# A change to a kernel

A Trainium2 kernel in Tile for eight cores. Each change is traced through the code before it is run; then its result is given, and at the end why.

## The inputs

From the reference program:

~~~python
D_MODEL = 1024
BATCH = 1
SEQ = 512
DEPTH = 2
CHUNK = 64
N_MIXERS = 2
N_A_LAYERS = (DEPTH + 1) // 2
N_B_LAYERS = DEPTH // 2
EPS = 1e-6
NEG_INF = -1e30
GMLP_CHUNK = 128
GMLP_FFN = 6 * D_MODEL
GMLP_HALF = GMLP_FFN // 2
GMLP_GROUPS = 8
GMLP_GROUP_WIDTH = GMLP_HALF // GMLP_GROUPS
HEAD_DIM = 64
N_Q_HEADS = D_MODEL // HEAD_DIM
N_KV_HEADS = 4
Q_PER_KV = N_Q_HEADS // N_KV_HEADS
Q_WIDTH = N_Q_HEADS * HEAD_DIM
KV_WIDTH = N_KV_HEADS * HEAD_DIM
WINDOW = 128
WINDOW_CHUNKS = WINDOW // CHUNK
ROPE_THETA = 10000.0
PEER_HEADS = 8
PEER_KEYS = 128
PEER_EXPERTS = PEER_KEYS * PEER_KEYS
PEER_QUERY_DIM = 256
PEER_HALF = PEER_QUERY_DIM // 2
PEER_TOPK = 16
PEER_TOKEN_BLOCK = 128
kernel_name = "hybrid_gmlp_swa_sink_peer_stream"
_drawn_inputs = setup_float32
def setup_float32(seed: int = 0) -> dict:
    key = jax.random.key(0)
    ks = jax.random.split(key, 24)
    f32 = jnp.float32
    nrm = lambda k, shape, scale: jax.random.normal(k, shape, f32) * scale
    return {
        "x": nrm(ks[0], (BATCH, SEQ, D_MODEL), 1.0),
        "mix_norm_g": 1.0 + nrm(ks[1], (DEPTH, D_MODEL), 0.01),
        "ffn_norm_g": 1.0 + nrm(ks[2], (DEPTH, D_MODEL), 0.01),
        "gmlp_w_in": nrm(ks[3], (N_A_LAYERS, D_MODEL, GMLP_FFN), D_MODEL ** -0.5),
        "gmlp_b_in": nrm(ks[4], (N_A_LAYERS, GMLP_FFN), 0.01),
        "gmlp_ln_g": 1.0 + nrm(ks[5], (N_A_LAYERS, GMLP_HALF), 0.01),
        "gmlp_ln_b": nrm(ks[6], (N_A_LAYERS, GMLP_HALF), 0.01),
        "gmlp_w_s": nrm(ks[7], (N_A_LAYERS, GMLP_GROUPS, GMLP_CHUNK, GMLP_CHUNK), 0.5 * GMLP_CHUNK ** -0.5),
        "gmlp_b_s": 1.0 + nrm(ks[8], (N_A_LAYERS, GMLP_GROUPS, GMLP_CHUNK), 0.1),
        "gmlp_w_out": nrm(ks[9], (N_A_LAYERS, GMLP_HALF, D_MODEL), GMLP_HALF ** -0.5),
        "gmlp_b_out": nrm(ks[10], (N_A_LAYERS, D_MODEL), 0.01),
        "attn_w_qkv": nrm(ks[11], (N_B_LAYERS, D_MODEL, Q_WIDTH + 2 * KV_WIDTH), D_MODEL ** -0.5),
        "attn_b_qkv": nrm(ks[12], (N_B_LAYERS, Q_WIDTH + 2 * KV_WIDTH), 0.01),
        "attn_q_gain": 1.0 + nrm(ks[13], (N_B_LAYERS, HEAD_DIM), 0.01),
        "attn_k_gain": 1.0 + nrm(ks[14], (N_B_LAYERS, HEAD_DIM), 0.01),
        "attn_sinks": nrm(ks[15], (N_B_LAYERS, N_Q_HEADS), 0.5),
        "attn_w_o": nrm(ks[16], (N_B_LAYERS, Q_WIDTH, D_MODEL), Q_WIDTH ** -0.5),
        "attn_b_o": nrm(ks[17], (N_B_LAYERS, D_MODEL), 0.01),
        "peer_w_query": nrm(ks[18], (DEPTH, D_MODEL, PEER_HEADS * PEER_QUERY_DIM), D_MODEL ** -0.5),
        "peer_keys_1": nrm(ks[19], (DEPTH, PEER_KEYS, PEER_HALF), PEER_HALF ** -0.5),
        "peer_keys_2": nrm(ks[20], (DEPTH, PEER_KEYS, PEER_HALF), PEER_HALF ** -0.5),
        "peer_expert_u": nrm(ks[21], (DEPTH, PEER_EXPERTS, D_MODEL), D_MODEL ** -0.5),
        "peer_expert_v": nrm(ks[22], (DEPTH, PEER_EXPERTS, D_MODEL), PEER_HEADS ** -0.5),
    }
def setup_float32(seed=0):
    import zlib
    import numpy as np
    out = dict(_drawn_inputs(seed))
    spreads = {}
    factors = {'gmlp_ln_g': 4.025,
     'gmlp_ln_b': 4.073,
     'attn_b_qkv': 3.53,
     'attn_q_gain': 8.0,
     'attn_k_gain': 8.0,
     'attn_sinks': 8.0,
     'attn_b_o': 3.815}
    for name, (base, spread) in spreads.items():
        noise = np.random.default_rng([zlib.crc32(name.encode()), seed]).standard_normal(out[name].shape)
        drawn = base * np.exp(spread * noise) if base else spread * noise
        out[name] = __import__('jax').numpy.asarray(drawn.astype(out[name].dtype))
    for name, factor in factors.items():
        out[name] = (out[name] * factor).astype(out[name].dtype)
    return out
def setup_inputs():
    return {k: jnp.asarray(v).astype(jnp.bfloat16) for k, v in setup_float32(0).items()}
~~~

## The kernel

This version passes the check below. Parts that the changes do not touch are left out, as marked.

~~~python
import numpy as np
import concourse.bass as bass
from concourse import mybir
ALU = mybir.AluOpType
ACT = mybir.ActivationFunctionType
AX = mybir.AxisListType
F32 = mybir.dt.float32
BF = mybir.dt.bfloat16
F16 = mybir.dt.float16
I32 = mybir.dt.int32
GROUPS = [list(range(8))]
EIGHT = ("core_a", "core_b", "hbm")
# ... lines 13 to 22 left out
def _rope_tables():
    pos = np.arange(512, dtype=np.float64)
    inv = 1.0 / (10000.0 ** (np.arange(0, 64, 2, dtype=np.float64) / 64))
    ang = pos[:, None] * inv[None, :]
    c, s = np.cos(ang), np.sin(ang)
    return np.concatenate([c, c, -s, s], axis=1).astype(np.float32)
CANDS = [(a, b) for a in range(16) for b in range(16) if (a + 1) * (b + 1) <= 16]
def kernel(tc, ins, outs, dbg=None):
# ... lines 31 to 37 stand in the diff
    mask_d = nc.inline_tensor(mask_np, name="mask_tab")
# ... lines 39 to 45 stand in the diff
        _n = [0]
        ET = mybir.EngineType
        ms = tc.manual_schedule(engines={ET.PE, ET.SP, ET.Activation, ET.DVE})
        ms.__enter__()
        def ct(shape, dt, name):
            return cp.tile(shape, dt, name=name)
        KB = 1024
        OFF = dict(WQ=0, UT=32 * KB, V=64 * KB, G=96 * KB, A=128 * KB, X=144 * KB, H=152 * KB, Y=160 * KB)
        def bt(shape, dt, name, region, off=0):
            return bp.tile(shape, dt, name=name, offset=OFF[region] + off)
        def mm(name="mm"):
            _n[0] += 1
            return pp.tile([128, 512], F32, name=f"{name}{_n[0]}", tag="mm", bufs=6)
        def trp():
            _n[0] += 1
            return pp.tile([128, 1024], BF, name=f"tr{_n[0]}", tag="tr", bufs=2)
        V, S, G, T = nc.vector, nc.scalar, nc.gpsimd, nc.tensor
        SP, AQ = nc.sync, nc.scalar
        x_in = ins["x"][0]
        w_in = ins["gmlp_w_in"][0].rearrange("(k p) c -> p k c", p=128)
# ... lines 66 to 84 stand in the diff
        G.dma_start(out=vec[16:32, :], in_=vrow(ins["ffn_norm_g"]))
        G.dma_start(out=vec[32:40, :], in_=vrow(ins["gmlp_b_out"]))
        G.dma_start(out=vec[40:48, :], in_=vrow(ins["attn_b_o"]))
        G.dma_start(out=vec[51:54, :], in_=vrow(ins["gmlp_ln_g"]))
        G.dma_start(out=vec[54:57, :], in_=vrow(ins["gmlp_ln_b"]))
        G.dma_start(out=vec[48:51, :], in_=ins["gmlp_b_in"][0, bass.ds(pid * 384, 384)].rearrange("(k p) -> k p", p=128))
        bvB = ct([128, 384], BF, "bvB")
        SP.dma_start(out=bvB[:], in_=ins["gmlp_b_in"][0:1, bass.ds(pid * 384 + 3072, 384)].to_broadcast([128, 384]))
        SP.dma_start(out=wraw[:, :, 0:384], in_=w_in[:, :, bass.ds(pid * 384, 384)])
        xo = bt([64, K], BF, "xo", "UT", 30 * KB)
        SP.dma_start(out=xo[:], in_=x_in[bass.ds(pid * 64, 64), :])
        wsr = ct([128, 128], BF, "wsr")
        SP.dma_start(out=wsr[:], in_=ins["gmlp_w_s"][0, 0])
        bsB = ct([128, 128], BF, "bsB")
        SP.dma_start(out=bsB[:], in_=ins["gmlp_b_s"][0].to_broadcast([128, 128]))
        codeB = ct([128, 64], I32, "codeB")
        SP.dma_start(out=codeB[:], in_=code_d[:, :].to_broadcast([128, 64]))
        wout = bt([128, 3, K], BF, "wout", "G", 24 * KB)
        SP.dma_start(out=wout[:], in_=ins["gmlp_w_out"][0].rearrange("(k p) d -> p k d", p=128))
        ur_at = [
            [("X", 0), ("X", 4)] + [("G", 4 * i) for i in range(6)],
            [("X", 0), ("X", 4)] + [("UT", 16 + 4 * i) for i in range(4)] + [("X", 0), ("X", 4)],
        ]
        ud = [ins["peer_expert_u"][l].rearrange("(a p) d -> p a d", p=128) for l in range(2)]
        vd = [ins["peer_expert_v"][l].rearrange("(a p) d -> p a d", p=128) for l in range(2)]
        wqd = [ins["peer_w_query"][l].rearrange("(k p) c -> p k c", p=128) for l in range(2)]
        ur, wq, kraw, Vt = {}, {}, {}, {}
        def load_u(l, i):
            reg, o = ur_at[l][i]
            ur[l, i] = bt([128, 2, K], BF, f"ur{l}_{i}", reg, o * KB)
            SP.dma_start(out=ur[l, i][:], in_=ud[l][:, i * 2 : i * 2 + 2, :])
        def load_wq(l):
            wq[l] = bt([128, 8, 2048], BF, f"wq{l}", "WQ")
            for i in range(4):
                SP.dma_start(out=wq[l][:, i * 2 : i * 2 + 2, :], in_=wqd[l][:, i * 2 : i * 2 + 2, :])
            kraw[l] = ct([128, 2, 128], BF, f"kraw{l}")
            SP.dma_start(out=kraw[l][:, 0, :], in_=ins["peer_keys_1"][l])
            SP.dma_start(out=kraw[l][:, 1, :], in_=ins["peer_keys_2"][l])
        hold = ct([1, 8], BF, "hold")
        nhold = [0]
        def hold_on(ap):
            SP.dma_start(out=hold[0:1, nhold[0] : nhold[0] + 1], in_=ap)
            nhold[0] += 1
        def load_v(l, after):
            hold_on(after)
            Vt[l] = [bt([128, 4, K], BF, f"V{l}_{i}", "V", i * 8 * KB) for i in range(4)]
            for q4 in range(4):
                for i in range(2):
                    SP.dma_start(
                        out=Vt[l][q4][:, i * 2 : i * 2 + 2, :], in_=vd[l][:, q4 * 4 + i * 2 : q4 * 4 + i * 2 + 2, :]
# ... lines 135 to 146 stand in the diff
        V.memset(mhalf[:], -0.5)
        def rstd_act(out, in_, n):
            p = out.shape[0]
# ... lines 150 to 158 stand in the diff
        hg = [bt([128, 8, 128], F32, f"hg{i}", "UT", (8 + 4 * i) * KB) for i in range(2)]
        ss0 = ct([128, 4], F32, "ss0")
        junk = bt([128, K], BF, "junk", "A", 12 * KB)
        v = bt([128, 4, 384], F32, "v", "A", 0)
        st = ct([128, 2, 4], F32, "st")
        jf = [ct([128, 384], F32, f"jf{i}") for i in range(2)]
        def prep_x(tt):
            tp = trp()
            for dt in range(8):
# ... lines 168 to 173 stand in the diff
                V.tensor_tensor(
                    out=f[:, h], in0=tv3[:, h], in1=mixg[0][:, h].unsqueeze(2).to_broadcast([128, 4, 128]), op=ALU.mult
                )
                S.copy(xh[:, h, cs], f[:, h])
            for h in hs_:
                V.tensor_tensor(out=xl[:, h, cs], in0=f[:, h], in1=xh[:, h, cs], op=ALU.subtract)
            S.activation(junk[:], xs[:, tt, :], ACT.Square, accum_out=ss0[:, tt : tt + 1])
# ... lines 181 to 192 stand in the diff
                out=f[:], in0=vps[tt][:, 0:384], scalar=rs0[:, tt : tt + 1], in1=bvB[:], op0=ALU.mult, op1=ALU.add
            )
            S.activation(v[:, tt, :], f[:], ACT.Gelu_apprx_tanh, accum_out=st[:, 0, tt : tt + 1])
            S.activation(f[:], v[:, tt, :], ACT.Square, accum_out=st[:, 1, tt : tt + 1])
        prep_x(0)
# ... lines 198 to 202 left out
        rsB = bt([128, 512], F32, "rsB", "G", 30 * KB)
        mm_v(2)
        tp = trp()
        T.transpose(tp[:, 0:128], vec[:], ident[:])
        vecT = ct([128, 64], F32, "vecT")
        V.tensor_copy(vecT[:], tp[:, 0:64])
# ... lines 209 to 211 left out
        tp = trp()
        T.transpose(tp[:, 0:128], wsr[:], ident[:])
        wsT = ct([128, 128], BF, "wsT")
        V.tensor_copy(wsT[:], tp[:, 0:128])
        V.memset(wsT[64:128, 0:64], 0.0)
        xT_ = [ct([128, 8, 64], F32, f"xT{i}") for i in range(2)]
        xoT = xT_[1]
        tp = trp()
        for dt in range(8):
            T.transpose(tp[:, dt * 64 : (dt + 1) * 64], xo[:, dt * 128 : (dt + 1) * 128], ident[0:64, 0:64])
        V.tensor_tensor(
            out=xoT[:], in0=tp[:, 0:512].rearrange("p (k t) -> p k t", k=8),
            in1=bout.unsqueeze(2).to_broadcast([128, 8, 64]), op=ALU.add,
        )
        mm_v(3)
# ... lines 227 to 242 stand in the diff
            V.scalar_tensor_tensor(
                out=tcs[:, c3, :], in0=rwp[:, 0:128], scalar=lnb[:, c3 : c3 + 1], in1=bsB[:], op0=ALU.mult, op1=ALU.add
            )
        u = bt([128, 3, 512], F32, "u", "UT", 24 * KB)
# ... lines 247 to 253 left out
        yh = bt([128, 3, 4, 8, 16], BF, "yh", "H", 0)
        yl = bt([128, 3, 4, 8, 16], BF, "yl", "H", 3 * KB)
        ym = [bt([128, 512], F32, f"ym{i}", "A", (12 + 2 * i) * KB) for i in range(2)]
        ym.append(bt([128, 512], F32, "ym2", "A", 0))
        with tc.collective(replica_groups=GROUPS, shared_outs=[stR[:]], sems=1) as cc:
            (sm,) = cc.sems
            cc.remote_dma_broadcast_einops(
                stR[:], st[:].rearrange("p a b -> p (a b)"), remote_sem=sm, repeat="R p f -> S p R f"
            )
            cc.wait_inc(sm, 16, acquire=[stR[:]])
# ... lines 264 to 266 left out
        def mm_u(c3, dts):
            if c3 not in ups:
# ... lines 269 to 301 left out
        V.tensor_reduce(out=sp[:], in_=stR[:].rearrange("p r k -> p k r"), axis=AX.X, op=ALU.add)
        V.tensor_scalar(out=mu[:], in0=sp[:, 0:4], scalar1=1.0 / 3072, scalar2=None, op0=ALU.mult)
        V.tensor_tensor(out=m2[:], in0=mu[:], in1=mu[:], op=ALU.mult)
        V.scalar_tensor_tensor(out=var[:], in0=sp[:, 4:8], scalar=1.0 / 3072, in1=m2[:], op0=ALU.mult, op1=ALU.subtract)
        V.tensor_scalar(out=var[:], in0=var[:], scalar1=0.0, scalar2=1e-6, op0=ALU.max, op1=ALU.add)
        G.tensor_tensor(out=var[:], in0=var[:], in1=mhalf[:], op=ALU.pow)
# ... lines 308 to 358 left out
        def flip_pe(l, h, tag="tr"):
            i, a = h // 2, h % 2
            q = i // 2
            if (l, q) not in UT:
                UT[l, q] = bt([128, 4, 8, 128], BF, f"UT{l}_{q}", "UT", q * 8 * KB)
            tp = trp()[:] if tag == "tr" else mm("f")[:].bitcast(BF)
            for dt in range(8):
                T.transpose(tp[:, dt * 128 : (dt + 1) * 128], ur[l, i][:, a, dt * 128 : (dt + 1) * 128], ident[:])
            dst = UT[l, q][:, (i % 2) * 2 + a].rearrange("p k e -> p (k e)")
            return lambda eng: S.copy(dst, tp) if eng == "S" else V.tensor_copy(dst, tp)
        def flip(l, h, eng, tag="tr"):
            flip_pe(l, h, tag)(eng)
        keyT = [ct([128, 2, 128], BF, f"keyT{l}") for l in range(2)]
        def flip_keys(l):
            tp = trp()
            for i in range(2):
                T.transpose(tp[:, i * 128 : (i + 1) * 128], kraw[l][:, i, :], ident[:])
            V.tensor_copy(keyT[l][:].rearrange("p a n -> p (a n)"), tp[:, 0:256])
        def send_piece(cc, k, send, recv, nh_):
            pat = "R (S p) h d -> S (R p) h d" if nh_ == 2 else "R (S p) d -> S (R p) d"
            cc.remote_dma_broadcast_einops(recv[:], send[:], remote_sem=cc.sems[k], rearrange=pat)
            cc.wait_inc(cc.sems[k], 16, acquire=[recv[:]])
        def sum_pieces(recvs, js, nh_, xout, xin, dts=range(8)):
            acc = mm("acc")
            d0, n, m = dts[0], len(dts), len(js) * 16
            for q, recv in enumerate(recvs):
                for k in range(n):
                    o = acc[:, k * m + q * 16 : k * m + q * 16 + 16]
                    for i in range(nh_):
                        src = recv[:, i, k * 128 : (k + 1) * 128] if nh_ == 2 else recv[:, k * 128 : (k + 1) * 128]
                        T.matmul(o, lhsT=src, rhs=sel[:], start=(i == 0), stop=(i == nh_ - 1))
            ts = slice(js[0] * 16, js[0] * 16 + m)
            V.tensor_tensor(
# ... lines 392 to 426 stand in the diff
            xg = ct([128, 8, 64], F32, "xg")
            sq = ct([128, 8, 64], BF, "sq")
            rsb = ct([128, 64], F32, "rsb")
            hb = ct([128, 8, 64], F16, "hb")
            hl = ct([128, 8, 64], F16, "hl")
            class Norm:
                def __init__(self, xt, gain, ts, out, lo=None):
                    self.xt, self.gain, self.ts, self.out, self.lo = xt, gain, ts, out, lo
                    self.n = ts.stop - ts.start
                    self.p = None
                def square(self, dts=slice(0, 8)):
                    ts, k = self.ts, dts.stop - dts.start
                    S.activation(sq[:, dts, ts], self.xt[:, dts, ts], ACT.Square)
                    V.tensor_tensor(
                        out=xg[:, dts, ts], in0=self.xt[:, dts, ts],
                        in1=self.gain[:, dts].unsqueeze(2).to_broadcast([128, k, self.n]), op=ALU.mult,
                    )
                def total(self, dts=slice(0, 8)):
                    if self.p is None:
                        self.p = mm("ss")
                    for dt in range(dts.start, dts.stop):
                        T.matmul(self.p[:, 0 : self.n], lhsT=onesb[:], rhs=sq[:, dt, self.ts], start=(dt == 0), stop=(dt == 7))
                def scale(self, apply=True):
                    rstd_act(rsb[:, self.ts], self.p[:, 0 : self.n], 1024)
                    self.rb = rsb[:, self.ts].unsqueeze(1).to_broadcast([128, 8, self.n])
# ... lines 452 to 458 stand in the diff
                    V.tensor_tensor(out=self.lo[:, :, ts], in0=xg[:, :, ts], in1=self.out[:, :, ts], op=ALU.subtract)
            tA, tB = slice(0, 48), slice(48, 64)
            nA = Norm(xT_[0], ffng[0], tA, hb, hl)
            nB = Norm(xT_[0], ffng[0], tB, hb, hl)
            f1 = flip_pe(0, 1, "mm")
            f0("V")
            nA.square()
            f1("S")
            nA.total()
            f2 = flip_pe(0, 2)
# ... lines 469 to 475 stand in the diff
        nB.total()
        f5 = flip_pe(0, 5, "mm")
        nB.scale()
        f3("S")
        f4("V")
        fl = [(f5, "S"), (flip_pe(0, 6), "V"), (flip_pe(0, 7, "mm"), "S")]
        if dbg: nc.gpsimd.dma_start(out=dbg["x1"][:, :], in_=xT_[0][:].rearrange("p k t -> p (k t)"))
        tv = ct([128, 8, 16], F32, "tv")
        ti = ct([128, 8, 16], I32, "ti")
# ... lines 485 to 487 left out
        tci = ct([128, 2, 64], I32, "tci")
# ... lines 489 to 494 left out
        G.memset(cand[:], -3.0e38)
        NC = len(CANDS)
        def peer(l, after_send, s_fill, o_hook, finish, fr=()):
            split = l == 0
            qh = bt([128, 16, 64], F16, f"qh{l}", "G", 0)
            ql = bt([128, 16, 64], F16, f"ql{l}", "G", 2 * KB) if split else None
            sc = bt([128, 8, 128], F32, f"sc{l}", "G", 4 * KB)
# ... lines 502 to 505 left out
            with tc.collective(replica_groups=GROUPS, shared_outs=[hT[:]], sems=1) as cc:
                cc.remote_dma_broadcast_einops(
                    hT[:].rearrange("p r k t -> p r (k t)"), hb[:].rearrange("p k t -> p (k t)"),
                    remote_sem=cc.sems[0], repeat="R p f -> S p R f",
                )
                cc.wait_inc(cc.sems[0], 16, acquire=[hT[:]])
# ... lines 512 to 640 left out
            def one_hot(j, hb_):
                tb = j * 2 + hb_
                ts = slice(tb * 8, tb * 8 + 8)
# ... lines 644 to 661 left out
            def send_gate(cc, k, j):
                cc.remote_dma_broadcast_einops(
                    Gr[j][:].rearrange("p r t a -> p r (t a)"), Gs[j][:].rearrange("p s t a -> p s (t a)"),
                    remote_sem=cc.sems[k], rearrange="R p S f -> S p R f",
                )
                cc.wait_inc(cc.sems[k], 16, acquire=[Gr[j][:]])
# ... lines 668 to 673 left out
            with tc.collective(replica_groups=GROUPS, shared_outs=[t[:] for t in Gr[0:2]], sems=2) as cc:
# ... lines 675 to 697 left out
            with tc.collective(replica_groups=GROUPS, shared_outs=[t[:] for t in outs_], sems=8 + len(fr)) as cc:
# ... lines 699 to 718 left out
                for n, (j, cs, i) in enumerate(parts):
                    p = mm("O")
                    w = cs.stop - cs.start
                    for a in range(16):
# ... lines 723 to 726 left out
                        if i == 5 and a == 4:
                            finish(cc, 3, orecv[3])
                            o_hook(5)
                    dst = osend[i][:, cs] if j < 3 else osend[i][:]
                    (V.tensor_copy if n % 2 else S.copy)(dst, p[:, 0:w])
                    if j == 3 or cs.start:
                        send_piece(cc, i, osend[i], orecv[i], 1)
                    if cs.start == 0:
                        mids[j]()
                        o_hook(j)
                finish(cc, 4, orecv[4])
                o_hook(4)
                finish(cc, 5, orecv[5])
        wqkv = [bt([128, 5, 1536], BF, "wqkv0", "G", 0), bt([128, 3, 1536], BF, "wqkv1", "Y", 0)]
        wo = bt([128, 8, K], BF, "wo", "G", 16 * KB)
# ... lines 742 to 748 left out
        snk = ct([128, 16], BF, "snk")
        sinkB = ct([128, 2, 2, 2], F32, "sinkB")
        msink = ct([128, 8], F32, "msink")
        h16 = ct([128, 8, 64], F16, "h16")
# ... lines 753 to 759 stand in the diff
                G.memset(bq[:], 0.0)
                SP.dma_start(out=bq[0:1, :], in_=ins["attn_b_qkv"][:, :])
                for i in range(2):
                    SP.dma_start(out=rope[i * 64 : i * 64 + 64, :], in_=rope_d[bass.ds(pid * 64, 64), :])
                SP.dma_start(out=mcolB[:], in_=mask_d[bass.ds(pid, 1), 0:1].to_broadcast([128, 1]))
                SP.dma_start(out=gq[:, 0, :], in_=ins["attn_q_gain"][:, :].to_broadcast([128, 64]))
                SP.dma_start(out=gq[:, 1, :], in_=ins["attn_k_gain"][:, :].to_broadcast([128, 64]))
                SP.dma_start(out=snk[:], in_=ins["attn_sinks"][:, :].to_broadcast([128, 16]))
                SP.dma_start(out=wqkv[1][:], in_=wd[:, 5:8, :])
                for i in range(2, 6):
                    load_u(1, i)
            if k == 1:
                load_u(1, 0)
                load_u(1, 1)
                SP.dma_start(out=wqkv[0][:, 0:3, :], in_=wd[:, 0:3, :])
                SP.dma_start(out=wqkv[0][:, 3:5, :], in_=wd[:, 3:5, :])
                flip_keys(1)
            if k == 2:
                for g2 in range(2):
                    V.tensor_copy(
# ... lines 780 to 785 stand in the diff
                for i in range(2):
                    V.tensor_tensor(out=rt[:, i, 0, :], in0=rope[:, 0:64], in1=gq[:, i, :], op=ALU.mult)
                    V.tensor_tensor(out=rt[:, i, 1, 0:32], in0=rope[:, 64:96], in1=gq[:, i, 32:64], op=ALU.mult)
                    V.tensor_tensor(out=rt[:, i, 1, 32:64], in0=rope[:, 96:128], in1=gq[:, i, 0:32], op=ALU.mult)
                V.tensor_scalar(out=rtq[:], in0=rt[:, 0], scalar1=0.125, scalar2=None, op0=ALU.mult)
            if k == 3:
                aA.square()
            if k == 5:
                aA.total()
                aA.scale()
            if k == 4:
                for h in range(3):
                    fa.append(flip_pe(1, h, "mm"))
                fa[0]("V")
                fa[1]("S")
        def finish0(cc, i, recv):
            j, dts = [(0, range(8)), (1, range(8)), (2, range(8)), (3, range(4)), (3, range(4, 6)), (3, range(6, 8))][i]
            sum_pieces([recv], [j], 1, xT_[1], xT_[0], dts)
# ... lines 804 to 822 left out
        G.tensor_tensor(out=xb[:], in0=xT_[1][:], in1=bo.unsqueeze(2).to_broadcast([128, 8, 64]), op=ALU.add)
# ... lines 824 to 826 left out
        def proj(out, dt, c0, w):
            if dt < 8:
                T.matmul(out, lhsT=h16[:, dt, :], rhs=w_at(dt)[:, c0 : c0 + w], start=(dt == 0), stop=False)
            else:
                T.matmul(out, lhsT=first[:, 0:64], rhs=bq[:, c0 : c0 + w], start=False, stop=True)
# ... lines 832 to 837 left out
        kk = ct([128, 256], F16, "kk")
        vv = ct([128, 256], F16, "vv")
        kvr = [bt([64, 8, 256], F16, f"kvr{i}", "A", i * 4 * KB) for i in range(2)]
        wk = bt([128, 256], F32, "wk", "A", 8 * KB)
        wk2 = bt([128, 256], F32, "wk2", "A", 9 * KB)
# ... lines 843 to 845 left out
        wsk = bt([128, 256], F32, "wsk", "H", 2 * KB)
        q16 = bt([128, 512], F16, "q16", "H", 0)
        qf16 = bt([128, 512], F16, "qf16", "H", 1 * KB)
        hss = [ct([128, 8], F32, f"hss{i}") for i in range(2)]
        h3 = lambda ap: ap.rearrange("p (h d) -> p h d", d=64)
        def rope_sin(out, src, tab, pr, n):
            for lo, hi in ((0, 32), (32, 0)):
                V.tensor_tensor(
                    out=h3(out)[:, :, lo : lo + 32], in0=h3(src)[:, :, hi : hi + 32],
                    in1=tab[pr, lo : lo + 32].unsqueeze(1).to_broadcast([pr.stop - pr.start, n, 32]), op=ALU.mult,
                )
# ... lines 857 to 863 stand in the diff
                cc.wait_inc(cc.sems[i], 16, acquire=[kvr[i][:]])
            S.activation(wsk[pk, :], pk_[pk, 0:256], ACT.Square)
            rope_sin(wk2[pk, :], pk_[pk, 0:256], rt[:, 1, 1, :], pk, 4)
            S.copy(vv[0:64, :], pv_[0:64, 0:256])
            V.tensor_reduce(out=hk, in_=h3(wsk[pk, :]), axis=AX.X, op=ALU.add)
            rstd_act(hk, hk, 64)
# ... lines 870 to 877 stand in the diff
            send_kv(1, vv[0:64, :])
        hold_on(kvr[1][0:1, 7, 255:256].bitcast(BF))
        wd = ins["attn_w_o"][0].rearrange("(k p) d -> p k d", p=128)
        for i in range(4):
            SP.dma_start(out=wo[:, i * 2 : i * 2 + 2, :], in_=wd[:, i * 2 : i * 2 + 2, :])
        S.activation(wsq[:], pq[:], ACT.Square)
        S.copy(q16[:], pq[:])
        V.tensor_reduce(out=hss[0][:], in_=h3(wsq[:]), axis=AX.X, op=ALU.add)
        rstd_act(hss[0][:], hss[0][:], 64)
        rope_sin(wq2[:], q16[:], rtq[:, 1, :], aq, 8)
        V.tensor_tensor(out=h3(wq1[:]), in0=h3(q16[:]), in1=rtq[:, 0, :].unsqueeze(1).to_broadcast([128, 8, 64]), op=ALU.mult)
        V.tensor_tensor(out=wq1[:], in0=wq1[:], in1=wq2[:], op=ALU.add)
        kg = lambda ap: ap.rearrange("p (k g d) -> p k g d", k=2, g=4)
        V.tensor_tensor(
            out=qf16[:].rearrange("p (g k d) -> p k g d", g=4, k=2), in0=kg(wq1[:]),
            in1=hss[0][:].rearrange("p (k g) -> p k g", k=2).unsqueeze(3).to_broadcast([128, 2, 4, 64]), op=ALU.mult,
        )
# ... lines 895 to 902 stand in the diff
            for hg in range(2):
                T.transpose(tk16[:, hg * 64 : hg * 64 + 64], kk[ps_, hg * 128 : (hg + 1) * 128], ident16[ps_, ps_])
            V.tensor_copy(kT[:, :, c0 : c0 + 64], tk16[:, 0:128].rearrange("p (g t) -> p g t", g=2))
        qT = bt([128, 2, 4, 64], F16, "qT", "A", 14336)
        tq16 = trp()[:].bitcast(F16)
        flip_k(1, 0, mm("tk")[:].bitcast(F16))
# ... lines 909 to 918 stand in the diff
                    rows = slice(kv2 * 64, kv2 * 64 + 64)
                    g = hg * 2 + gp
                    T.matmul(
                        sps[kv2][:, g * 128 : (g + 1) * 128], lhsT=qT[rows, hg, gp * 2 : gp * 2 + 2, :].rearrange("p g t -> p (g t)"),
                        rhs=kT[rows, hg, :], start=False, stop=True, skip_group_check=True,
                    )
        nmx = ct([128, 8], F32, "nmx")
        se = ct([128, 8], F32, "se")
        den = ct([128, 8], F32, "den")
        pe = bt([128, 8, 128], F16, "pe", "H", 2 * KB)
        pn = bt([128, 8, 128], F16, "pn", "H", 4 * KB)
# ... lines 930 to 937 stand in the diff
            for g in range(b * 4, b * 4 + 4):
                S.activation(
# ... lines 940 to 947 stand in the diff
        def soft_scale(b):
            V.tensor_tensor(out=den[:, bs[b]], in0=den[:, bs[b]], in1=se[:, bs[b]], op=ALU.add)
            V.reciprocal(den[:, bs[b]], den[:, bs[b]])
            for g in range(b * 4, b * 4 + 4):
                V.tensor_scalar(out=pn[:, g, :], in0=pe[:, g, :], scalar1=den[:, g : g + 1], scalar2=None, op0=ALU.mult)
        op = mm("op")
        oT = bt([128, 8, 64], F16, "oT", "A", 13 * KB)
        xps = [mm("xp0"), mm("xp1")]
        kts = lambda kv2: [hg * 4 + kv2 * 2 + gp for hg in range(2) for gp in range(2)]
        tpps = {}
        def flip_p(b):
            tpp16 = tpps[b] = trp()[:].bitcast(F16)
            for g in range(4):
                T.transpose(tpp16[:, g * 128 : (g + 1) * 128], pn[:, b * 4 + g, :], ident16[:])
        def copy_p(b, cp):
            cp(pT[:, bs[b], :].rearrange("p g t -> p (g t)"), tpps[b][:, 0:512])
        def attend(b):
            for hg in range(2):
                for gp in range(2):
                    g = b * 4 + hg * 2 + gp
                    kt = hg * 4 + b * 2 + gp
                    c0 = (hg * 2 + b) * 64
                    for g2 in range(2):
                        T.matmul(
                            op[g2 * 64 : g2 * 64 + 64, kt * 64 : kt * 64 + 64], lhsT=vv[:, c0 : c0 + 64],
                            rhs=pT[:, g, g2 * 64 : g2 * 64 + 64], start=True, stop=True,
                        )
        def copy_o(b):
            o5 = oT[:].rearrange("p (h k g) t -> p h k g t", h=2, k=2)[:, :, b]
            S.copy(o5, op[:].rearrange("p (h k g t) -> p h k g t", h=2, k=2, g=2)[:, :, b])
        def out_proj(b, h):
            for dt in range(4):
                for i, kt in enumerate(kts(b)):
                    c0 = (h * 4 + dt) * 128
                    T.matmul(
                        xps[h][:, dt * 64 : (dt + 1) * 64], lhsT=wo[:, kt, c0 : c0 + 128], rhs=oT[:, kt, :],
# ... lines 984 to 1004 stand in the diff
            out_proj(1, h)
# ... lines 1006 to 1021 stand in the diff
        fr += [bt([16, 8, w], BF, f"fr{j}", "WQ", o * KB) for j, w, o in ((3, 512, 16), (4, 256, 24), (5, 256, 28))]
        fo = [bt([128, K], BF, f"fo{j}", "Y", j * 2 * KB) for j in range(4)]
        xtok = bt([128, K], F32, "xtok", "Y", 9 * KB)
# ... lines 1025 to 1032 stand in the diff
                G.tensor_copy(xpad[:, :, :, 0:16], xT_[0][:].rearrange("p k (j t) -> p k j t", j=4))
                for h in range(2):
                    p = mm("xt")
                    for i in range(4):
                        T.transpose(
                            p[:, i * 128 : (i + 1) * 128], xpad[:, h * 4 + i].rearrange("p j t -> p (j t)"), identf[:]
                        )
                    S.copy(xtok[:, h * 512 : h * 512 + 512], p[:])
        def finish1(cc, i, recv):
            js = slice(min(i, 3) * 32, min(i, 3) * 32 + 16)
            j = min(i, 3)
            cols = [slice(0, 512), slice(512, K)] if i < 3 else [[slice(0, 512)], [slice(512, 768)], [slice(768, K)]][i - 3]
            for cs in cols:
                acc = mm("acc")
                w = cs.stop - cs.start
                src = recv[:, cs] if i < 3 else recv[:]
                T.matmul(acc[:, 0:w], lhsT=sel8[:].rearrange("p r t -> p (r t)"), rhs=src, start=True, stop=True)
                V.tensor_tensor(out=fo[j][js, cs], in0=acc[js, 0:w], in1=xtok[js, cs], op=ALU.add)
            cs = slice(cols[0].start, cols[-1].stop)
            cc.remote_dma_broadcast_einops(fr[i][:], fo[j][js, cs], remote_sem=cc.sems[8 + i], repeat="R p f -> S p R f")
            cc.wait_inc(cc.sems[8 + i], 16, acquire=[fr[i][:]])
            nc.sync.dma_start(out=out_d[j][:, :, cs], in_=fr[i][:])
        peer(1, after_send1, s_fill1, lambda k: None, finish1, fr)
        ms.__exit__(None, None, None)
~~~

## The check

Each version is built for the chip and then run in the instruction-level simulator with its race detector on. The run must end, and the outputs must be finite and agree with the reference within bounds. A version can fail by a data race, a semaphore race, a deadlock, NaN or inf, wrong values, a read of memory that it has not written, or a refusal by the build. The simulator fills memory that was never written with NaN and refuses most reads of bytes that still belong to an earlier tile. Tile gives a tile its slot at its first write; tiles of one tag take their slots in the order in which the code first writes them, while other ready work may be reordered; a deadlock over slots is found when the kernel is built. The race detector takes semaphore waits and drains, with what follows from them, as order. Queue order serves between TensorE's matmuls and transposes, except in the row-tile case below; on another engine it does not order a compute instruction's write after an earlier compute instruction's read, whatever the distance. It also counts as data races, when nothing orders them, two engines on one PSUM bank and 32-partition quadrant, reads included; two matmuls from different row tiles of one tiling mode into one bank and quadrant; and two Pool instructions in which different Q7 cores both read or both write the same 16 partitions, the cores being counted from each operand's start partition. A wait on an engine's compute instruction covers its earlier compute instructions. Most reads of SBUF or PSUM bytes last written under another tensor's name are refused, padding included.

## Change 1, to the kernel above

~~~diff
--- before.py
+++ after.py
@@ -31,7 +31,6 @@
     nc = tc.nc
     K = 1024
     PS = bass.MemoryType.PSUM
-    pid = nc.partition_id()
     rope_d = nc.inline_tensor(_rope_tables(), name="rope_tab")
     mask_np = np.zeros((8, 128), np.float32)
     mask_np[0, :64] = -1e30
@@ -39,7 +38,6 @@
     code_np = np.zeros((1, 64), np.int32)
     code_np[0, : len(CANDS)] = [a * 16 + b for a, b in CANDS]
     code_d = nc.inline_tensor(code_np, name="code_tab")
-    id_d = nc.inline_tensor(np.eye(128, dtype=np.float32), name="ident_tab")
     with tc.tile_pool(name="const", bufs=1) as cp, tc.tile_pool(name="big", bufs=1) as bp, tc.tile_pool(
         name="ps", bufs=1, space=PS
     ) as pp:
@@ -66,19 +64,27 @@
         xs = bt([128, 4, K], BF, "xs", "V", 0)
         S.preload_act_table_set("gelu_apprx_tanh_and_others")
         wraw = bt([128, 8, 768], BF, "wraw", "V", 16 * KB)
-        identf = ct([128, 128], F32, "identf")
-        AQ.dma_start(out=identf[:], in_=id_d[:, :])
+        onesb = ct([128, 128], BF, "onesb")
+        V.memset(onesb[:], 1.0)
+        dif_i = ct([128, 128], I32, "dif_i")
+        G.iota(dif_i[:], [[1, 128]], base=0, channel_multiplier=-1)
         vec = ct([128, 128], BF, "vec")
         V.memset(vec[:], 0.0)
         vrow = lambda ap: ap.rearrange("l (k p) -> (l k) p", p=128)
         AQ.dma_start(out=vec[0:16, :], in_=vrow(ins["mix_norm_g"]))
+        wps = mm("warm")
+        for _ in range(24):
+            T.matmul(wps[:, 0:128], lhsT=onesb[:], rhs=onesb[:], start=True, stop=True)
+        ident = ct([128, 128], BF, "ident")
+        V.tensor_scalar(out=ident[:], in0=dif_i[:], scalar1=0, scalar2=None, op0=ALU.is_equal)
         wv = lambda i: SP.dma_start(
             out=wraw[:, i * 4 : i * 4 + 4, 384:768], in_=w_in[:, i * 4 : i * 4 + 4, bass.ds(pid * 384 + 3072, 384)]
         )
         xload = lambda tt: SP.dma_start(out=xs[:, tt, :], in_=x_in[tt * 128 : (tt + 1) * 128, :])
         xload(0)
+        xload(1)
+        pid = nc.sync.partition_id()
         wv(0)
-        xload(1)
         wv(1)
         xload(2)
         xload(3)
@@ -135,12 +141,7 @@
                     )
         for i in range(8):
             load_u(0, i)
-        ident = ct([128, 128], BF, "ident")
-        V.tensor_copy(ident[:], identf[:])
-        onesf = ct([128, 128], F32, "onesf")
-        V.memset(onesf[:], 1.0)
-        onesb = ct([128, 128], BF, "onesb")
-        V.memset(onesb[:], 1.0)
+        identf = ct([128, 128], F32, "identf")
         epst = ct([128, 1], F32, "epst")
         V.memset(epst[:], 1e-6)
         mhalf = ct([128, 4], F32, "mhalf")
@@ -150,9 +151,6 @@
             S.activation(out, in_, ACT.Ln, bias=epst[128 - p : 128, :], scale=1.0 / n)
             S.activation(out, out, ACT.Exp, scale=-0.5)
         mixT = ct([128, 16], F32, "mixT")
-        tp = trp()
-        T.transpose(tp[:, 0:16], vec[0:16, :], ident[0:16, 0:16])
-        V.tensor_copy(mixT[:], tp[:, 0:16])
         mixg = [mixT[:, 0:8], mixT[:, 8:16]]
         xh = bt([128, 8, 512], BF, "xh", "V", 8 * KB)
         xl = bt([128, 8, 512], BF, "xl", "UT", 0)
@@ -168,6 +166,10 @@
                 T.transpose(tp[:, dt * 128 : (dt + 1) * 128], xs[:, tt, dt * 128 : (dt + 1) * 128], ident[:])
             cs = slice(tt * 128, tt * 128 + 128)
             tv3 = tp[:].rearrange("p (k t) -> p k t", k=8)
+            if tt == 0:
+                tp = trp()
+                T.transpose(tp[:, 0:16], vec[0:16, :], ident[0:16, 0:16])
+                V.tensor_copy(mixT[:], tp[:, 0:16])
             f = hg[tt % 2]
             hs_ = [slice(0, 4), slice(4, 8)]
             for h in hs_:
@@ -181,12 +183,13 @@
         vps = {}
         def mm_v(tt):
             p = vps[tt] = mm("v")
-            for i, xx in enumerate((xh, xl)):
-                for dt in range(8):
-                    T.matmul(
-                        p[:, 0:384], lhsT=xx[:, dt, tt * 128 : (tt + 1) * 128], rhs=wraw[:, dt, 384:768],
-                        start=(dt == 0 and i == 0), stop=(dt == 7 and i == 1),
-                    )
+            for dts in (range(0, 4), range(4, 8)):
+                for i, xx in enumerate((xh, xl)):
+                    for dt in dts:
+                        T.matmul(
+                            p[:, 0:384], lhsT=xx[:, dt, tt * 128 : (tt + 1) * 128], rhs=wraw[:, dt, 384:768],
+                            start=(dt == 0 and i == 0), stop=(dt == 7 and i == 1),
+                        )
         def out_v(tt):
             f = jf[tt % 2]
             V.scalar_tensor_tensor(
@@ -227,16 +230,27 @@
         rs0 = ct([128, 4], F32, "rs0")
         V.tensor_scalar(out=rs0[:], in0=ss0[:], scalar1=1.0 / K, scalar2=1e-6, op0=ALU.mult, op1=ALU.add)
         G.tensor_tensor(out=rs0[:], in0=rs0[:], in1=mhalf[:], op=ALU.pow)
-        diag = bt([128, 4, 128], F32, "diag", "H", 6 * KB)
-        for tt in range(4):
-            V.tensor_scalar(out=diag[:, tt, :], in0=identf[:], scalar1=rs0[:, tt : tt + 1], scalar2=None, op0=ALU.mult)
+        V.tensor_copy(identf[:], ident[:])
+        diag = bt([128, 2, 4, 128], BF, "diag", "H", 6 * KB)
+        rsh = ct([128, 4], BF, "rsh")
+        rs2 = ct([128, 2, 4], F32, "rs2")
+        V.tensor_copy(rsh[:], rs0[:])
+        V.tensor_copy(rs2[:, 0], rsh[:])
+        V.tensor_tensor(out=rs2[:, 1], in0=rs0[:], in1=rs2[:, 0], op=ALU.subtract)
+        for i in range(2):
+            for tt in range(4):
+                V.tensor_scalar(
+                    out=diag[:, i, tt, :], in0=ident[:], scalar1=rs2[:, i, tt : tt + 1], scalar2=None, op0=ALU.mult
+                )
         for tt in range(4):
             out_v(tt)
         rwp = mm("rw")
         T.matmul(rwp[:, 0:128], lhsT=onesb[:], rhs=wsT[:], start=True, stop=True)
         rsB_p = mm("rsB")
-        for t2 in range(4):
-            T.matmul(rsB_p[:, t2 * 128 : (t2 + 1) * 128], lhsT=onesf[:], rhs=diag[:, t2, :], start=True, stop=True)
+        for i in range(2):
+            T.matmul(
+                rsB_p[:], lhsT=onesb[:], rhs=diag[:, i].rearrange("p t c -> p (t c)"), start=(i == 0), stop=(i == 1)
+            )
         S.copy(rsB[:], rsB_p[:])
         tcs = ct([128, 3, 128], F32, "tcs")
         for c3 in range(3):
@@ -392,35 +406,38 @@
                 out=xout[:, d0 : d0 + n, ts], in0=acc[:, 0 : n * m].rearrange("p (k t) -> p k t", k=n),
                 in1=xin[:, d0 : d0 + n, ts], op=ALU.add,
             )
-        gsend = [bt([128, 2, K], BF, f"gsend{j}", "V", j * 4 * KB) for j in range(4)]
-        grecv = [bt([128, 2, K], BF, f"grecv{j}", "V", (16 + j * 4) * KB) for j in range(4)]
-        with tc.collective(replica_groups=GROUPS, shared_outs=[t[:] for t in grecv], sems=4) as cc:
+        gp = [(j, slice(0, K)) for j in range(3)] + [(3, slice(0, 512)), (3, slice(512, 768)), (3, slice(768, K))]
+        gsend, grecv = [], []
+        for i, (j, cs) in enumerate(gp):
+            o, w = j * 4 * KB + cs.start * 4, cs.stop - cs.start
+            gsend.append(bt([128, 2, w], BF, f"gsend{i}", "V", o))
+            grecv.append(bt([128, 2, w], BF, f"grecv{i}", "V", 16 * KB + o))
+        with tc.collective(replica_groups=GROUPS, shared_outs=[t[:] for t in grecv], sems=6) as cc:
+            def mm_o(p, j, cs, c3):
+                for i, w in enumerate((yh, yl)):
+                    T.matmul(
+                        p[:, 0 : cs.stop - cs.start], lhsT=w[:, c3, j].rearrange("p s i -> p (s i)"), rhs=wout[:, c3, cs],
+                        start=(c3 == 0 and i == 0), stop=(c3 == 2 and i == 1),
+                    )
+            def out_o(i, p, o, w):
+                S.copy(gsend[i][:, 0, o : o + w], p[:, 0:w])
+                V.tensor_tensor(out=gsend[i][:, 1, o : o + w], in0=p[:, 0:w], in1=gsend[i][:, 0, o : o + w], op=ALU.subtract)
+            hf_ = [slice(0, 512), slice(512, K)]
             ops = {(j, hf): mm("o") for j in range(3) for hf in range(2)}
-            def mm_o(j, hfs, c3):
-                for i, w in enumerate((yh, yl)):
-                    for hf in hfs:
-                        T.matmul(
-                            ops[j, hf][:], lhsT=w[:, c3, j].rearrange("p s i -> p (s i)"),
-                            rhs=wout[:, c3, hf * 512 : hf * 512 + 512],
-                            start=(c3 == 0 and i == 0), stop=(c3 == 2 and i == 1),
-                        )
-            def out_o(j, hf):
-                cs = slice(hf * 512, hf * 512 + 512)
-                S.copy(gsend[j][:, 0, cs], ops[j, hf][:])
-                V.tensor_tensor(out=gsend[j][:, 1, cs], in0=ops[j, hf][:], in1=gsend[j][:, 0, cs], op=ALU.subtract)
             for c3 in range(3):
                 for j in range(3):
-                    mm_o(j, range(2), c3)
+                    for hf in range(2):
+                        mm_o(ops[j, hf], j, hf_[hf], c3)
             for j in range(3):
                 for hf in range(2):
-                    out_o(j, hf)
+                    out_o(j, ops[j, hf], hf * 512, 512)
                 send_piece(cc, j, gsend[j], grecv[j], 2)
-            for hf in range(2):
-                ops[3, hf] = mm("o")
+            for i in range(3, 6):
+                p = mm("o")
                 for c3 in range(3):
-                    mm_o(3, (hf,), c3)
-                out_o(3, hf)
-            send_piece(cc, 3, gsend[3], grecv[3], 2)
+                    mm_o(p, 3, gp[i][1], c3)
+                out_o(i, p, 0, gp[i][1].stop - gp[i][1].start)
+                send_piece(cc, i, gsend[i], grecv[i], 2)
             flip_keys(0)
             f0 = flip_pe(0, 0)
             sum_pieces(grecv[0:3], range(3), 2, xT_[0], xoT)
@@ -452,7 +469,10 @@
                     if apply:
                         self.apply()
                 def apply(self):
-                    V.tensor_tensor(out=self.out[:, :, self.ts], in0=xg[:, :, self.ts], in1=self.rb, op=ALU.mult)
+                    for d in (slice(0, 4), slice(4, 8)) if self.n == 64 else (slice(0, 8),):
+                        V.tensor_tensor(
+                            out=self.out[:, d, self.ts], in0=xg[:, d, self.ts], in1=self.rb[:, d], op=ALU.mult
+                        )
                 def low(self):
                     ts = self.ts
                     V.tensor_tensor(out=xg[:, :, ts], in0=xg[:, :, ts], in1=self.rb, op=ALU.mult)
@@ -469,7 +489,8 @@
             f3 = flip_pe(0, 3, "mm")
             f2("V")
             nA.scale(False)
-            sum_pieces(grecv[3:4], [3], 2, xT_[0], xoT)
+            for i, d in ((3, range(4)), (4, range(4, 6)), (5, range(6, 8))):
+                sum_pieces(grecv[i : i + 1], [3], 2, xT_[0], xoT, d)
         nB.square()
         f4 = flip_pe(0, 4)
         nA.apply()
@@ -753,7 +774,7 @@
         sk = sinkB[:].rearrange("p k g q -> p (k g q)")
         aA = Norm(xT_[1], mixg[1], tA, h16)
         aB = Norm(xT_[1], mixg[1], tB, h16)
-        fa = []
+        fa, prev = [], []
         def during_out0(k):
             wd = ins["attn_w_qkv"][0].rearrange("(k p) c -> p k c", p=128)
             if k == 0:
@@ -780,6 +801,7 @@
                         sinkB[g2 * 64 : g2 * 64 + 64].rearrange("p k g q -> p g k q"),
                         snk[g2 * 64 : g2 * 64 + 64, :].rearrange("p (g k q e) -> p g k q e", g=2, k=2, q=2)[:, :, :, :, g2],
                     )
+                prev.append((nc.vector.partition_id() + 7) % 8)
                 V.tensor_scalar(out=msink[:], in0=sk, scalar1=-1.0, scalar2=None, op0=ALU.mult)
                 V.memset(mrow[:], 0.0)
                 V.tensor_copy(mrow[:, :, 64:128], mcolB[:].unsqueeze(1).to_broadcast([128, 4, 64]))
@@ -857,7 +879,6 @@
         pk = slice(64, 128)
         hk = hss[1][pk, 0:4]
         aq = slice(0, 128)
-        prev = (pid + 7) % 8
         with tc.collective(replica_groups=GROUPS, shared_outs=[t[:] for t in kvr], sems=2) as cc:
             def send_kv(i, src):
                 cc.remote_dma_broadcast_einops(kvr[i][:], src, remote_sem=cc.sems[i], repeat="R p f -> S p R f")
@@ -870,8 +891,8 @@
             V.tensor_tensor(
                 out=h3(wk[pk, :]), in0=h3(pk_[pk, 0:256]), in1=rt[pk, 1, 0, :].unsqueeze(1).to_broadcast([64, 4, 64]), op=ALU.mult
             )
-            V.tensor_tensor(out=wk[pk, :], in0=wk[pk, :], in1=wk2[pk, :], op=ALU.add)
-            V.tensor_tensor(
+            G.tensor_tensor(out=wk[pk, :], in0=wk[pk, :], in1=wk2[pk, :], op=ALU.add)
+            G.tensor_tensor(
                 out=h3(kk[pk, :]), in0=h3(wk[pk, :]), in1=hk.unsqueeze(2).to_broadcast([64, 4, 64]), op=ALU.mult
             )
             send_kv(0, kk[pk, :])
@@ -895,8 +916,10 @@
         sps = [mm("as0"), mm("as1")]
         for kv2 in range(2):
             T.matmul(sps[kv2][:], lhsT=first[:], rhs=mrow[:].rearrange("p g k -> p (g k)"), start=True, stop=True)
-        fa.append(flip_pe(1, 5, "mm"))
         fa[4]("S")
+        for h in (5, 6):
+            fa.append(flip_pe(1, h, "mm"))
+        fa[5]("S")
         kT = bt([128, 2, 128], F16, "kT", "A", 15360)
         def flip_k(half, c0, tk16):
             ps_ = slice(half * 64, half * 64 + 64)
@@ -909,10 +932,9 @@
         for g in range(4):
             T.transpose(tq16[:, g * 128 : (g + 1) * 128], qf16[:, g * 128 : (g + 1) * 128], ident16[:])
         S.copy(qT[:].rearrange("p h g t -> p g h t"), tq16[:, 0:512].rearrange("p (g h t) -> p g h t", g=4, h=2))
-        V.tensor_copy(kk[0:64, :], kvr[0][:, bass.ds(prev, 1), :].rearrange("p o f -> p (o f)"))
+        V.tensor_copy(kk[0:64, :], kvr[0][:, bass.ds(prev[0], 1), :].rearrange("p o f -> p (o f)"))
         flip_k(0, 64, trp()[:].bitcast(F16))
-        V.tensor_copy(vv[64:128, :], kvr[1][:, bass.ds(prev, 1), :].rearrange("p o f -> p (o f)"))
-        fa[5]("V")
+        V.tensor_copy(vv[64:128, :], kvr[1][:, bass.ds(prev[0], 1), :].rearrange("p o f -> p (o f)"))
         for hg in range(2):
             for gp in range(2):
                 for kv2 in range(2):
@@ -930,8 +952,8 @@
         pT = bt([128, 8, 128], F16, "pT", "H", 6 * KB)
         bs = [slice(b * 4, b * 4 + 4) for b in range(2)]
         s3 = lambda b: sps[b][:].rearrange("p (g k) -> p g k", g=4)
-        fa.append(flip_pe(1, 6, "mm"))
-        fa.append(flip_pe(1, 7, "mm"))
+        for h in (7, 8, 9):
+            fa.append(flip_pe(1, h, "mm" if h != 8 else "tr"))
         for b in range(2):
             V.tensor_reduce(out=nmx[:, bs[b]], in_=s3(b), axis=AX.X, op=ALU.max, negate=True)
             V.tensor_tensor(out=nmx[:, bs[b]], in0=nmx[:, bs[b]], in1=msink[:, bs[b]], op=ALU.min)
@@ -940,8 +962,8 @@
                     pe[:, g, :], sps[b][:, g % 4 * 128 : g % 4 * 128 + 128], ACT.Exp, bias=nmx[:, g : g + 1],
                     accum_out=den[:, g : g + 1],
                 )
-        V.tensor_tensor(out=se[:], in0=sk, in1=nmx[:], op=ALU.add)
-        S.activation(se[:], se[:], ACT.Exp)
+            V.tensor_tensor(out=se[:, bs[b]], in0=sk[:, bs[b]], in1=nmx[:, bs[b]], op=ALU.add)
+            S.activation(se[:, bs[b]], se[:, bs[b]], ACT.Exp)
         fa[6]("V")
         load_u(1, 6)
         load_u(1, 7)
@@ -984,21 +1006,20 @@
                         start=(b == 0 and i == 0 and dt == 0), stop=(i == 3), skip_group_check=True,
                     )
         soft_scale(0)
-        fa.append(flip_pe(1, 8, "mm"))
         flip_p(0)
         copy_p(0, V.tensor_copy)
+        fa[7]("V")
         soft_scale(1)
         attend(0)
         copy_o(0)
-        fa[7]("V")
-        flip_p(1)
-        copy_p(1, S.copy)
-        fa[8]("V")
         out_proj(0, 0)
         out_proj(0, 1)
+        flip_p(1)
+        copy_p(1, V.tensor_copy)
         attend(1)
         copy_o(1)
-        fa.append(flip_pe(1, 9, "mm"))
+        fa[8]("V")
+        fa[9]("S")
         pN = Norm(xT_[0], ffng[1], slice(0, 64), hb)
         for h in range(2):
             dts = slice(h * 4, h * 4 + 4)
@@ -1006,16 +1027,17 @@
             V.tensor_tensor(
                 out=xT_[0][:, dts], in0=xps[h][:, 0:256].rearrange("p (k t) -> p k t", k=4), in1=xb[:, dts], op=ALU.add
             )
-            pN.square(dts)
-        fa[9]("V")
+        for h in range(2):
+            pN.square(slice(h * 4, h * 4 + 4))
         for h in range(10, 12):
-            fa.append(flip_pe(1, h, "mm" if h % 2 else "tr"))
-        pN.total()
-        fa.append(flip_pe(1, 12))
+            fa.append(flip_pe(1, h, "mm"))
+        pN.total(slice(0, 4))
+        pN.total(slice(4, 8))
+        for h in (12, 13):
+            fa.append(flip_pe(1, h))
         pN.scale()
-        fa[10]("S")
-        fa[11]("V")
-        fa[12]("S")
+        for h, e in zip(range(10, 14), "SVSV"):
+            fa[h](e)
         if dbg: nc.gpsimd.dma_start(out=dbg["x3"][:, :], in_=xT_[0][:].rearrange("p k t -> p (k t)"))
         out_d = outs[0][0].rearrange("(r j t) d -> j t r d", j=4, t=16)
         fr = [bt([16, 8, K], BF, f"fr{j}", "UT", j * 16 * KB) for j in range(2)] + [bt([16, 8, K], BF, "fr2", "WQ", 0)]
@@ -1025,8 +1047,8 @@
         def after_send1():
             S.preload_act_table_set("gelu_apprx_tanh_and_others")
         def s_fill1(a):
-            if a < 3:
-                flip(1, 13 + a, "S")
+            if a < 2:
+                flip(1, 14 + a, "S")
             if a == 2:
                 xpad = bt([128, 8, 4, 32], F32, "xpad", "G", 20 * KB)
                 G.memset(xpad[:], 0.0)
~~~

### Trace

1. Hunks in order.
   - Head: `pid = nc.partition_id()` and `id_d` are removed.
   - Load block: `identf` DMA removed. `onesb` is set early, `dif_i` filled by a Pool iota, 24 warm matmuls go into one `mm` tile, `ident` comes from `is_equal`, and `pid = nc.sync.partition_id()` follows `xload(1)`.
   - `onesf` removed; `identf` becomes an empty tile; the `mixT` transpose moves into `prep_x(0)`.
   - `mm_v`: dt halves are outermost.
   - `diag`: BF high/low pair, with new `rsh` and `rs2`; `rsB_p` becomes two matmuls.
   - Gate output: six pieces in region V, six semaphores.
   - `apply` is split in two; the j=3 sum is split in three.
   - `prev` moves into `during_out0(2)` as a list, from `nc.vector`.
   - Two K operations move to Pool.
   - Flips 5 to 15 are re-ordered among tags `mm` and `tr`; the sink exponent is per half; `pN` is re-ordered.

2. Who reads `pid`, and on which engine? Before, it came from `nc.partition_id()`, with no engine named. After, it is `pid = nc.sync.partition_id()`. Printed readers on SP: `wv`, the `bvB` load, `wraw[:, :, 0:384]`, `xo`, `rope_d[bass.ds(pid * 64, 64), :]` and `mask_d[bass.ds(pid, 1), 0:1]`. All are written `SP.dma_start` with `SP = nc.sync`, so they suit an SP value. `wv` is a lambda first called after `pid` is bound, so Python finds the name.

3. One printed reader is not on SP: `G.dma_start(out=vec[48:51, :], in_=ins["gmlp_b_in"][0, bass.ds(pid * 384, 384)]...)`, where `G` is `nc.gpsimd`. The diff leaves this line alone. Its source address is `pid * 384`, computed from what SP was asked to read. The Trainium skill's architecture page gives every engine its own instruction stream and sequencer, with semaphores as the link between them. A value in SP's register is therefore not in Pool's register, and no printed line fetches the id for Pool. The change itself treats the values as per engine: for the VectorE copies it takes a separate `nc.vector.partition_id()`. No `nc.gpsimd.partition_id()` is printed. This DMA is traced on every build, so an address expression over another engine's register has to be refused there. That rests on the value being bound to the engine named; the Trainium skill does not say how the builder reports it.

4. Is `prev` sound? `prev.append((nc.vector.partition_id() + 7) % 8)` runs at k=2. It is read by `V.tensor_copy(kk[0:64, :], kvr[0][:, bass.ds(prev[0], 1), :]...)` and its `vv` twin, both on VectorE. Engine and reader match. The calls to `during_out0` are left out.

5. `ident` and `identf`. The iota writes column minus partition, so `is_equal` 0 gives 1 on the diagonal, over all 128 partitions, before the first transpose. `identf` is first written by `V.tensor_copy(identf[:], ident[:])` ahead of `diag`; the printed reader is the final `xpad` transpose, later. `onesf` has no printed reader left. The warm tile is written from the set `onesb`, each matmul with `start=True`, and nobody reads it. `mm` has six slots, so it delays nothing.

6. `mixT` in `prep_x(0)`: `tv3` is taken from the first `tp` before `tp` is rebound, so two `tr` tiles live in two slots. `mixT` is copied on VectorE before the multiply by `mixg[0]`. The order closes.

7. `mm_v`: first trip dt 0, i 0 has start; dt 4 with i 0 has neither flag; last dt 7, i 1 has stop. That is one group of 16 matmuls. `diag` holds 2·4·128·2 = 2048 bytes, equal to the old 4·128·4. The two `rsB_p` matmuls each cover all 512 columns, start on i=0 and accumulate on i=1, so the high and low parts add up. Precision is near 16 bits.

8. Gate pieces: offsets 0, 4, 8, 12, 14 and 15 KiB; sizes 4, 4, 4, 2, 1 and 1 KiB. They touch without overlap, and `grecv` repeats this from 16 KiB. Pieces use semaphores 0 to 5 of `sems=6`, one wait of 16 each. In `sum_pieces`, piece 4 has `d0=4, n=2`, reads columns 0 to 255 of a 256-wide receive tile and writes `xT_[0][:, 4:6, 48:64]`. Pieces 3 and 5 cover dt 0–3 and 6–7.

9. Pool K path: `wk`, `wk2`, `hk` and `kk` are SBUF, so the no-PSUM rule holds. Both instructions start every operand at partition 64, so each Q7 core meets only its own rows. Each shared row of `wk` stays on one core.

10. Do the flips deadlock? Before the softmax, `as0`, `as1`, f6, f7 and f9 hold five `mm` slots; `op` can take the sixth. `fa[6]`, the exponents and `fa[7]` free slots for `xp0` and `xp1`. In `tr`, f8 stays live from its flip until `fa[8]("V")` after `copy_o(1)`. `flip_p(0)` uses the other slot, and `copy_p(0, ...)` frees it for `flip_p(1)`. Slots come from a free pool, so f8's slot is not demanded and no cycle forms.

11. Overwrites of `ur`: flip 8 opens UT[1,2] at 16–24 KiB, over ur(1,2) and ur(1,3), whose last reader is flip 7, just before. Flip 12 opens UT[1,3] at 24–32 KiB, over ur(1,4) and ur(1,5), last read by flip 11, earlier. Flips 14 and 15 remain in `s_fill1`, so each h is done once.

12. Softmax and `pN`: `se` is now handled in halves, each after its `nmx` half. `pN.total(slice(0, 4))` starts at dt 0, and the second call stops at dt 7 in the same `p`. `apply` halves `rb` along its dt axis. No fault here.

13. Weighing: the buffers, semaphores, banks and flips close. What stays open is step 3: the bias load on Pool uses an id read for SP only. It would be met while the kernel is built, ahead of any run-time effect. The doubt is whether the builder can evaluate that expression on another engine. The forecast is a refusal by the build.

Verdict before the run: the build refuses it (chance of passing: 36 in 100).

### Result

The version was refused by the build.

~~~text
AssertionError: Invalid engine Pool for AP AP(tensor=DRamTensorHandle(name='gmlp_b_in', shape=VecI64([1, 6144]), dtype=dt.bfloat16, base_partition=0, manual_sbuf_range=None, manual_base_name=None, donated_from=None), offset=RuntimeValue(val=BinaryOp(left=RuntimeValue(val=RegisterHandle(name="SP_tmp_partition_id_144", engine=SP), min_val=0, max_val=7, guaranteed_mod_val=0, out_of_modulus=1), right=RuntimeValue(val=384, min_val=384, max_val=384, guaranteed_mod_val=0, out_of_modulus=384), op=mult), min_val=0, max_val=2688, guaranteed_mod_val=0, out_of_modulus=384), ap=[[128, 3], [1, 128]], const_val=None, runtime_checks=(), dep_tracking_offset=None)
~~~

## Trying a fix

Step 3 found this: "Invalid engine Pool" is the `G` load of `vec[48:51, :]`; `SP_tmp_partition_id_144` is `pid`, the factor 384 and `[[128, 3], [1, 128]]` are that line's slice. Issuing it on SP, like every other printed `pid` load, supplies the owning engine.

~~~diff
--- before.py
+++ after.py
@@ -94,5 +94,5 @@
         G.dma_start(out=vec[51:54, :], in_=vrow(ins["gmlp_ln_g"]))
         G.dma_start(out=vec[54:57, :], in_=vrow(ins["gmlp_ln_b"]))
-        G.dma_start(out=vec[48:51, :], in_=ins["gmlp_b_in"][0, bass.ds(pid * 384, 384)].rearrange("(k p) -> k p", p=128))
+        SP.dma_start(out=vec[48:51, :], in_=ins["gmlp_b_in"][0, bass.ds(pid * 384, 384)].rearrange("(k p) -> k p", p=128))
         bvB = ct([128, 384], BF, "bvB")
         SP.dma_start(out=bvB[:], in_=ins["gmlp_b_in"][0:1, bass.ds(pid * 384 + 3072, 384)].to_broadcast([128, 384]))
~~~

The address is now evaluated on SP, which owns the register, after `pid` is bound. The load casts nothing and fills the same three rows of `vec`, so SP can issue it; it waits only for the early `V.memset(vec[:], 0.0)`, which waits for nothing on SP. No tile or slot is added. What weighs against a pass is a left-out use of `pid` on another engine, or a later fault that the refusal hid. Chance of passing: 77 in 100.

The patched version passed the check.

The run confirms the cause and the patch, with no second fault showing; the patched version was not run on a chip. The patch cures the fault and keeps the change's single SP read of the id. It gives up only the Pool queue for this one load, which now takes its place in SP's order. A separate id read for Pool would be another place to mend; no run tested it.

## Why change 1 failed

The message names the clash: the access pattern's offset holds a register of SP, and Pool is to issue the load. An access pattern whose offset holds one engine's register has to be issued by that engine. The Trainium skill's architecture page supports it with a separate instruction stream and sequencer for each engine. Before the change, `pid = nc.partition_id()` named no engine, so the same expression served loads on SP and on Pool and, through `prev`, copies on VectorE.

On a chip. The build refuses this version, so no program exists and nothing reaches a chip.

The trace in hindsight. The forecast was right. Step 3 decided it: it named the `gmlp_b_in` load on `G` as the one printed reader of `pid` off SP and expected the refusal. The result settles the doubt left in step 13, whether the builder can evaluate an SP expression on another engine: for this load on Pool it refuses.

Step 4 leaves the calls to `during_out0` to left-out lines. The patched version passed with those lines and the slots of step 10 unchanged.

To carry over. When a change turns an engine-neutral runtime value such as `nc.partition_id()` into one read on a single engine, list every access pattern that uses the value and check that the same engine issues it, unchanged lines included. A use on another engine needs a value read on that engine, as `prev` has from `nc.vector.partition_id()`, or has to move to the engine that read it.
